# A change to a kernel

A Trainium2 kernel in Tile for eight cores. Each change is traced through the code before it is run; then its result is given, and at the end why.

## The inputs

From the reference program:

~~~python
D_MODEL = 2048
BATCH = 1
SEQ = 512
DEPTH = 1
CHUNK = 64
MEM_LEN = 256
EPS = 1e-6
GDN_HEAD_DIM = 128
GDN_WIDTH = D_MODEL // 2
GDN_HEADS = GDN_WIDTH // GDN_HEAD_DIM
CONV_WIDTH = 4
S5_WIDTH = D_MODEL // 2
S5_GROUP = 16
S5_GROUPS = S5_WIDTH // S5_GROUP
S5_STATE = 64
XA_HEADS = 4
XA_WIDTH = D_MODEL // 2
XA_HEAD_DIM = XA_WIDTH // XA_HEADS
N_BRANCHES = 3
IN_SPLITS = (3 * GDN_WIDTH, GDN_WIDTH, GDN_HEADS, GDN_HEADS, S5_WIDTH, S5_WIDTH, XA_WIDTH, XA_WIDTH, N_BRANCHES * D_MODEL)
kernel_name = 'hybrid_gdn_s5_memxattn_block'
_drawn_inputs = setup_float32
def setup_float32(seed: int = 0) -> dict:
    key = jax.random.key(0)
    ks = jax.random.split(key, 28)
    f32 = jnp.float32
    L, G, P = DEPTH, S5_GROUPS, S5_STATE
    def nrm(k, shape, scale):
        return jax.random.normal(k, shape, f32) * scale
    in_width = sum(IN_SPLITS)
    dt = jnp.exp(jax.random.uniform(ks[6], (L, GDN_HEADS), f32, math.log(1e-3), math.log(1e-1)))
    n_idx = jnp.arange(P, dtype=f32)
    return {
        'x': nrm(ks[0], (BATCH, SEQ, D_MODEL), 1.0),
        'mem': nrm(ks[1], (BATCH, MEM_LEN, D_MODEL), 1.0),
        'norm_g': 1.0 + nrm(ks[2], (L, D_MODEL), 0.02),
        'w_in': nrm(ks[3], (L, D_MODEL, in_width), D_MODEL ** -0.5),
        'conv_w': nrm(ks[4], (L, CONV_WIDTH, 3 * GDN_WIDTH), CONV_WIDTH ** -0.5),
        'gdn_a_log': jnp.log(jax.random.uniform(ks[5], (L, GDN_HEADS), f32, 1.0, 16.0)),
        'gdn_dt_bias': dt + jnp.log(-jnp.expm1(-dt)),
        'gdn_norm_g': 1.0 + nrm(ks[7], (L, GDN_HEAD_DIM), 0.02),
        's5_lambda_re': -0.5 + nrm(ks[8], (L, G, P), 0.01),
        's5_lambda_im': math.pi * n_idx + nrm(ks[9], (L, G, P), 0.01),
        's5_log_dt': jax.random.uniform(ks[10], (L, G), f32, math.log(1e-3), math.log(1e-1)),
        's5_b_re': nrm(ks[11], (L, G, P, S5_GROUP), (2 * S5_GROUP) ** -0.5),
        's5_b_im': nrm(ks[12], (L, G, P, S5_GROUP), (2 * S5_GROUP) ** -0.5),
        's5_c_re': nrm(ks[13], (L, G, S5_GROUP, P), (2 * P) ** -0.5),
        's5_c_im': nrm(ks[14], (L, G, S5_GROUP, P), (2 * P) ** -0.5),
        's5_d': nrm(ks[15], (L, S5_WIDTH), 1.0),
        's5_w_glu': nrm(ks[16], (L, S5_WIDTH, 2 * S5_WIDTH), S5_WIDTH ** -0.5),
        'mem_norm_g': 1.0 + nrm(ks[17], (L, D_MODEL), 0.02),
        'w_kv_mem': nrm(ks[18], (L, D_MODEL, 2 * XA_WIDTH), D_MODEL ** -0.5),
        'w_br_a': nrm(ks[19], (L, GDN_WIDTH, D_MODEL), GDN_WIDTH ** -0.5),
        'w_br_b': nrm(ks[20], (L, S5_WIDTH, D_MODEL), S5_WIDTH ** -0.5),
        'w_br_c': nrm(ks[21], (L, XA_WIDTH, D_MODEL), XA_WIDTH ** -0.5),
        'w_out': nrm(ks[22], (L, D_MODEL, D_MODEL), D_MODEL ** -0.5),
        'final_g': 1.0 + nrm(ks[23], (D_MODEL,), 0.02),
    }
def setup_float32(seed=0):
    import zlib
    import numpy as np
    out = dict(_drawn_inputs(seed))
    spreads = {}
    factors = {'norm_g': 5.057,
     'gdn_norm_g': 31.615,
     's5_lambda_re': 64.0,
     's5_lambda_im': 64.0,
     's5_log_dt': 64.0,
     's5_b_re': 64.0,
     's5_b_im': 64.0,
     's5_c_re': 64.0,
     's5_c_im': 64.0,
     'mem_norm_g': 8.0,
     'final_g': 8.274}
    for name, (base, spread) in spreads.items():
        noise = np.random.default_rng([zlib.crc32(name.encode()), seed]).standard_normal(out[name].shape)
        drawn = base * np.exp(spread * noise) if base else spread * noise
        out[name] = __import__('jax').numpy.asarray(drawn.astype(out[name].dtype))
    for name, factor in factors.items():
        out[name] = (out[name] * factor).astype(out[name].dtype)
    return out
def setup_inputs():
    return {k: jnp.asarray(v).astype(jnp.bfloat16) for k, v in setup_float32(0).items()}
~~~

## The kernel

This version passes the check below. Parts that the changes do not touch are left out, as marked.

~~~python
import numpy as np
import ml_dtypes
from concourse import bass, mybir
BF = mybir.dt.bfloat16
F32 = mybir.dt.float32
ALU = mybir.AluOpType
ACT = mybir.ActivationFunctionType
AX = ("core_a", "core_b", "hbm")
EPS = 1e-6
MAGIC = 12582912.0
DBG = False
SLACK = 0.45
TWO_PI = 6.283185307179586
def input_shard_spec():
    return {
        "gdn_a_log": (None, AX),
        "gdn_dt_bias": (None, AX),
        "s5_lambda_re": (None, AX, None),
        "s5_lambda_im": (None, AX, None),
        "s5_log_dt": (None, AX),
        "s5_b_re": (None, AX, None, None),
        "s5_b_im": (None, AX, None, None),
# ... lines 23 to 46 left out
def kernel(tc, ins, outs):
    nc = tc.nc
    T = nc.tensor
    clk = [0.0]
# ... lines 51 to 53 left out
    class Eng:
        def __init__(self, eng, key, base, per):
            self.eng, self.key, self.base, self.per = eng, key, base, per
        def __getattr__(self, name):
# ... lines 58 to 60 left out
            def call(*a, **k):
                n = 1
                for d in (a[0] if a else k["out"]).shape[1:]:
                    n *= d
                t = max(now[0], busy[self.key]) + self.base + n * self.per
                fn_ = a[2] if name == "activation" and len(a) > 2 else None
                if fn_ is not None and fn_ != ACT.Copy:
                    need = {ACT.Sin: 9, ACT.Ln: 5}.get(fn_, 0)
# ... lines 69 to 75 left out
    V = Eng(nc.vector, "V", 0.12, 0.001)
    S = Eng(nc.scalar, "S", 0.1, 0.0008)
    G = Eng(nc.gpsimd, "G", 0.48, 0.0012)
# ... lines 79 to 83 left out
    def pj(shape, name="pj", dt=F32):
        return ps.tile(shape, dt, name=name, tag="pj", bufs=3)
    def pt(shape, tag):
        return ps.tile(shape, F32, name="pj", tag=tag, bufs=2)
    held = {"tp": 0, "gd": 0}
    def free(tag):
        held[tag] -= 1
    def tp(shape, dt=F32, name="tp"):
        held["tp"] += 1
        return ps.tile(shape, dt, name=name, tag="tp", bufs=2)
    def gd(shape, dt=F32, name="gd"):
        held["gd"] += 1
        return ps.tile(shape, dt, name=name, tag="gd", bufs=2)
    def s5(shape, dt=F32, name="s5"):
        return ps.tile(shape, dt, name=name, tag="s5", bufs=1)
    def mm(out, lhsT, rhs, start=True, stop=True):
        n = 1
        for d in rhs.shape[1:]:
            n *= d
        clk[0] += max(n, 48) * 0.000516
        now[0] = max(now[0], clk[0] + 0.1)
        return T.matmul(out, lhsT=lhsT, rhs=rhs, start=start, stop=stop)
    def tr(out, in_, idn):
        clk[0] += 0.067
        now[0] = max(now[0], clk[0] + 0.1)
        return T.transpose(out, in_, idn)
    def bc(ap, shape):
        return ap.to_broadcast(shape)
    x = ins["x"][0]
    w_in = ins["w_in"][0]
    def f2(shape, dt, name):
        return sb.tile(shape, dt, name=name, tag="f2", bufs=8)
    def b1(shape, dt=BF, name="b1"):
        return sb.tile(shape, dt, name=name, tag="b1", bufs=16)
    g8 = lambda n: sb.tile([128, 8, 512], BF, name=n, tag="g8", bufs=6)
    uTk = [sb.tile([128, 8, 256], BF, name=f"uT{q}") for q in range(4)]
    gba = sb.tile([64, 8, 32], BF, name="gba")
    gm, gKV, gA, gY, gC, gB = g8("gm"), g8("gKV"), g8("gA"), g8("gY"), g8("gC"), g8("gB")
    ev, chains, pend = {}, [], []
    dq = [17.6]
    def gather(dst, src, key, dur=2.913):
        s = cc.sems[next(sem_i)]
        inc = cc.remote_dma_broadcast_einops(dst, src, remote_sem=s, repeat="R p f -> S p R f")
        cc.wait_inc(s, inc, acquire=[dst])
        dq[0] = max(dq[0], now[0] + 0.4) + dur
        ev[key] = dq[0] + 0.3
        if DBG: print("GATHER", key, round(now[0], 1), round(dq[0], 1))
    def loaded(key, dur):
        dq[0] = max(dq[0], now[0] + 1.5) + dur
        ev[key] = dq[0] + 0.9
        if DBG: print("LOAD", key, round(now[0], 1), round(dq[0], 1))
    def fence(ap):
        V.memset(ap, 0.0)
# ... lines 137 to 141 left out
    cb = sb.tile([128, cb_np.shape[1]], BF, name="cb")
    cbd = nc.inline_tensor(cb_np, name="cbc")
    ngr = sb.tile([32, 128], BF, name="ngr")
    xs = sb.tile([96, 2048], BF, name="xs", tag="xt", bufs=4)
    prow = sb.tile([32, 128], BF, name="prow")
    ldt2 = sb.tile([4, 2], BF, name="ldt2")
    T1 = sb.tile([128, 2, 8, 4, 2, 16], BF, name="T1", tag="xt", bufs=4)
    xm = sb.tile([128, 4, 512], BF, name="xm", tag="xt", bufs=4)
    Bd = sb.tile([128, 2, 4, 2, 16], BF, name="Bd")
    Kb = f2([128, 8, 128], BF, "Kb")
    pcv = sb.tile([32, 128], BF, name="pcv")
    warm = b1([128, 512], BF, "warm")
    pre = sb.tile([128, 2], F32, name="pre")
# ... lines 155 to 158 left out
    wba = sb.tile([128, 16, 16], BF, name="wba")
# ... lines 160 to 167 left out
    cf = sb.tile([128, cf_np.shape[1]], F32, name="cf")
# ... lines 169 to 171 left out
    bri = sb.tile([128, 2, 4, 16], BF, name="bri")
    cri = sb.tile([128, 2, 64], BF, name="cri")
# ... lines 174 to 178 left out
    def wload(col0, n, tag, bufs, src=w_in, name="w", key=None, dur=2.913, slot=None):
        w = slot if slot is not None else sb.tile([128, 16, n], BF, name=name, tag=tag, bufs=bufs)
        if key:
            fence(w[:, 0, 0:1])
        nc.sync.dma_start(out=w[:], in_=src[:, bass.ds(col0, n)].rearrange("(k p) n -> p k n", p=128))
        if key:
            loaded(key, dur)
        return w
    w1k, w2k = ("w128", 5), ("w256", 4)
    wk_ = wload(pid * 128 + 1024, 128, *w1k, name="wk_")
    wt_ = {"wq": sb.tile([128, 16, 128], BF, name="wq_", tag="w128", bufs=5)}
    def wq_load(h):
        nc.sync.dma_start(out=wt_["wq"][:, 8 * h:8 * h + 8, :],
                          in_=w_in[1024 * h:1024 * h + 1024, bass.ds(pid * 128, 128)].rearrange("(k p) n -> p k n", p=128))
    wq_load(0)
    conv_w = ins["conv_w"][0]
    one8 = sb.tile([128, 8], F32, name="one8")
# ... lines 196 to 199 left out
    al = sb.tile([128, 2], BF, name="al")
# ... lines 201 to 206 left out
    ones_bf = sb.tile([128, 1], BF, name="ones_bf")
    V.memset(ones_bf[:], 1.0)
    c128 = sb.tile([128, 1], BF, name="c128")
    V.memset(c128[:], 128.0)
    mh = sb.tile([128, 8], F32, name="mh")
    V.memset(mh[:], -0.5)
    pw = pj([128, 512], "warmp")
    gT = sb.tile([128, 32], F32, name="gT")
    ss = sb.tile([96, 2], F32, name="ss")
    rs = sb.tile([96, 1], F32, name="rs")
    xn = [f2([96, 1024], BF, f"xn{h}") for h in range(2)]
    sba = sb.tile([64, 8, 4], BF, name="sba")
    sm_ = b1([128, 16, 32], BF, "smem")
    sxs = []
    def start():
# ... lines 222 to 235 left out
        S.activation(xn[1][:], xs[:, 1024:2048], ACT.Copy, scale=rs[:])
        put("xn1", 0.0)
        now[0] = busy["V"]
        yield 1
# ... lines 240 to 264 left out
        for k in range(16):
            mm(pba[:], sxs[k // 4][:, k % 4, :], wba[:, k, :], k == 0, k == 15)
        put("t0", 0.1)
        yield 0.3
        pbv = pba[:].rearrange("p (q e) -> p e q", q=2)
# ... lines 270 to 273 left out
        for h in range(2):
            V.tensor_tensor(sm_[:, 8 * h:8 * h + 8, :], pxt[h][:, :, 64:96], bc(gT[:, 16 + 8 * h:24 + 8 * h].unsqueeze(2), [128, 8, 32]), ALU.mult)
        put("ba_sent", 0.0)
    def wslot():
        return sb.tile([128, 16, 128], BF, name="w128", tag="w128", bufs=5)
    uv = [t[:].rearrange("p r (k n) -> p r k n", k=4) for t in uTk]
    mv = gm[:].rearrange("p r (k n) -> p r k n", k=16)
    def u_all(k):
        return uv[k // 4][:, :, k % 4, :]
    def u_tile(k, t):
        return uv[k // 4][:, 2 * t:2 * t + 2, k % 4, :]
    ba = sb.tile([128, 4, 2], F32, name="ba")
    sm = lambda n, c, dt=F32: sb.tile([128, c], dt, name=n)
    def put(key, lat):
        if DBG: print("PUT", key, round(clk[0],1), round(now[0],1), {k: round(v,1) for k,v in busy.items()}, held)
        ev[key] = (now[0] if lat < 3 else now[0] + lat)
    def ok(key):
        if key[0] == "#":
            return held[key[1:]] < 2
        if key == "dma":
            return dq[0] <= clk[0] + 4.0
        return ev.get(key, 1e9) <= clk[0]
    def spawn(gen, lat, pr=5):
        chains.append([max(clk[0], now[0]) if lat < 2 else now[0] + lat, gen, pr])
        chains.sort(key=lambda c: c[2])
    def after(lat, fn):
        pend.append((max(now[0], clk[0]) + 0.05, fn))
    def run_pending():
        for item in sorted([i for i in pend if i[0] <= clk[0]], key=lambda i: i[0]):
            pend.remove(item)
            now[0] = clk[0]
            item[1]()
    def ready(c):
        if isinstance(c, tuple):
            return c[0] <= clk[0] and busy[c[1]] <= clk[0] + SLACK
        return ok(c) if isinstance(c, str) else c <= clk[0]
    def when(c):
        if isinstance(c, tuple):
            return max(c[0], busy[c[1]] - SLACK)
        if c == "dma":
            return dq[0] - 4.0
        return ev.get(c, 1e9) if isinstance(c, str) else c
    def step_chain():
        for c in chains:
            if ready(c[0]):
                now[0] = clk[0]
                r = next(c[1], None)
                if r is None:
                    chains.remove(c)
                else:
                    c[0] = r if isinstance(r, str) else now[0]
                    if isinstance(r, str) and r[0] == "@":
                        c[0] = (clk[0] if last[0] == r[1] else now[0] - 0.1, r[1])
                return True
        return False
    def run(dense):
        cur = []
        while dense or cur or chains or pend:
# ... lines 332 to 352 left out
            for d in dense:
                ts.append(max([ev.get(n, 1e9) for n in d[0]] or [0.0]))
            nxt = min(ts)
            assert nxt < 1e8, ("stuck", [c[0] for c in chains], [d[0] for d in dense])
            clk[0] = max(clk[0], nxt)
    def proj(w, rhs, c0, n, done, nk=16, chunk=1):
        def gen():
            p = pj([128, n])
            for k in range(nk):
                r = rhs(k)
                o = p[:].rearrange("p (r n) -> p r n", r=r.shape[1]) if len(r.shape) == 3 else p[:]
                mm(o, w()[:, k, c0:c0 + 128], r, k == 0, k == nk - 1)
                if k % chunk == chunk - 1 and k < nk - 1:
                    yield 1
            after(0.15, lambda: done(p))
        return gen
    s5v, gv, feat = {}, {}, {}
    clk[0] = now[0] = 9.4
    held.update(tp=0, gd=0)
    busy.update(V=12.1, S=12.3, G=14.3)
    def s5_pre():
        yield "par"
        par = sb.tile([128, 32], F32, name="par")
# ... lines 376 to 391 left out
        mg = sb.tile([128, 4, 9], F32, name="mg")
# ... lines 393 to 401 left out
        def frac(dst, src, tmp):
            V.tensor_scalar(tmp, src, MAGIC, MAGIC, ALU.add, ALU.subtract)
            V.tensor_tensor(dst, src, tmp, ALU.subtract)
# ... lines 405 to 412 left out
        ph = sb.tile([128, 2, 4, 73], F32, name="ph", tag="f2", bufs=8)
        pt = sb.tile([128, 2, 4, 73], F32, name="pt", tag="f2", bufs=8)
# ... lines 415 to 425 left out
        sc = sb.tile([128, 2, 4, 73], F32, name="sc")
# ... lines 427 to 437 left out
        Cb = sb.tile([128, 2, 2, 64], BF, name="Cb")
# ... lines 439 to 446 left out
        Ct = sb.tile([128, 2, 128], F32, name="Ct")
# ... lines 448 to 452 left out
        Pr, Pi = (sb.tile([128, 4, 9], F32, name=n) for n in ("Pr", "Pi"))
# ... lines 454 to 477 left out
        Bb = sb.tile([128, 2, 4, 16], F32, name="Bb")
# ... lines 479 to 510 left out
        LU = sb.tile([128, 2, 8, 128], BF, name="LU", tag="xt", bufs=4)
# ... lines 512 to 521 left out
        s5v["LU"] = LU
        put("LU", 0.0)
        E = sb.tile([128, 2, 4, 9, 32], BF, name="E", tag="xt", bufs=4)
        sh2 = [128, 2, 9, 32]
# ... lines 526 to 552 left out
        m8 = sb.tile([128, 2, 4, 64], F32, name="m8")
# ... lines 554 to 557 left out
        s5v.update(LU=LU, E=E, Kb=Kb, m8=m8, sc=sc, dcol=dcol)
        put("s5pre", 1.5)
    spawn(start(), 0.0, -1)
    spawn(s5_pre(), 0.0, 3.5)
    pcT = sb.tile([128, 32], F32, name="pcT")
    gn05 = sb.tile([128, 1], F32, name="gn05")
    zs = b1([128, 512], BF, "zsa")
    rqk = sb.tile([128, 8], F32, name="rqk")
    rq, rk = rqk[:, 0:4], rqk[:, 4:8]
    def conv_w_t():
        yield "u0"
        yield "#tp"
        pp = tp([128, 32], BF)
        tr(pp[:], pcv[:], ident[0:32, 0:32])
        yield 0.3
        yield "@V"
        V.tensor_copy(pcT[:], pp[:])
        free("tp")
        yield "@V"
        V.tensor_scalar(gn05[:], pcT[:, 12:13], 0.5, None, ALU.mult)
        put("pcT", 0.0)
    spawn(conv_w_t(), 0.5, 0)
    def conv(b, p):
        yield "pcT"
        pad = sb.tile([128, 515], BF, name=f"pad{b}", tag="pad", bufs=2)
# ... lines 583 to 603 left out
        if b == 2:
            put("v", 0.7)
            return
        yield 0.6
# ... lines 608 to 613 left out
        for c in range(4):
            mm(pnorm[:, c:c + 1], sq[:, c * 128:(c + 1) * 128], c128[:, 0:1] if b == 0 else ones_bf[:, 0:1])
        yield 0.2
        h = slice(4 * b, 4 * b + 4)
        yield "@V"
        V.tensor_scalar(rqk[:, h], pnorm[:], (512 if b == 0 else 4) * EPS, None, ALU.add)
        free("gd")
        yield "@G"
        G.tensor_tensor(rqk[:, h], rqk[:, h], mh[:, 0:4], ALU.pow)
        put("knorm" if b else "qnorm", 1.0)
    def decay():
        yield "ba"
# ... lines 626 to 700 left out
        gv.update(eg=eg, edm=edm, beta=beta, bv25=bv25, egr=egr)
        put("decay", 0.7)
        put("egr", 0.7)
    def gdn():
        yield "knorm"
# ... lines 706 to 710 left out
        edms = sb.tile([128, 4, 128], BF, name="edms", tag="b1", bufs=16)
# ... lines 712 to 720 left out
        def tok(src, nm):
            p = tp([128, 4, 128], BF)
            for c in range(4):
                tr(p[:, c, :], src[:, c * 128:(c + 1) * 128], ident)
            return p
        def scal(a):
            return bc(a.unsqueeze(2), [128, 4, 128])
        t4 = lambda n, dt=BF: sb.tile([128, 4, 128], dt, name=n, tag="b1", bufs=16)
# ... lines 729 to 759 left out
        U = t4("U")
# ... lines 761 to 764 left out
        def y2(n):
            return sb.tile([128, 2, 128], BF, name=n, tag="h2", bufs=12)
        sh2h = [128, 2, 128]
        YX = [None, None]
        def inverse(h):
            Y = y2("Y")
# ... lines 771 to 777 left out
            X = y2("X")
# ... lines 779 to 783 left out
            for li in range(6):
                Y, X = YX[h]
# ... lines 786 to 790 left out
                P = y2("P")
# ... lines 792 to 813 left out
                yield 0.5
            put(f"inv{h}", 0.0)
        spawn(inverse(0), 0.6, 0.8)
        spawn(inverse(1), 1.2, 0.8)
# ... lines 818 to 830 left out
        QK = t4("QK")
# ... lines 832 to 842 left out
        def Yc(c):
            return YX[c // 2][0][:, c % 2, :]
# ... lines 845 to 886 left out
        for c in range(4):
# ... lines 888 to 897 left out
            vn = sb.tile([128, 128], BF, name="vn", tag="vn", bufs=2)
# ... lines 899 to 902 left out
            if c < 3:
# ... lines 904 to 907 left out
                Sn = sb.tile([128, 128], BF, name="Sn", tag="Sn", bufs=2)
                if c:
                    yield "@V"
                    V.scalar_tensor_tensor(Sn[:], St[:], eg[:, 8 + c:9 + c], pS[:], ALU.mult, ALU.add)
                else:
                    yield "@V"
                    V.tensor_copy(Sn[:], pS[:])
# ... lines 915 to 922 left out
            S.activation(sb.tile([128, 128], BF, name="oj", tag="oj", bufs=2)[:], pO[:, c % 2], ACT.Square, accum_out=os4[:, c:c + 1])
            if c % 2:
                spawn(finish(c, pO), 0.6, 0.7)
    def s5_main():
        yield "LU"
        yield "xm"
        LU = s5v["LU"]
# ... lines 930 to 938 left out
        Vt = sb.tile([128, 2, 4, 64], F32, name="Vt", tag="f2", bufs=8)
# ... lines 940 to 955 left out
        gs = sb.tile([128, 2, 4, 64], F32, name="gs", tag="f2", bufs=8)
# ... lines 957 to 959 left out
        hp = sb.tile([128, 2, 4, 64], BF, name="hp")
# ... lines 961 to 999 left out
        ys = sb.tile([128, 512], F32, name="ys", tag="f2", bufs=8)
        yield "@V"
        V.scalar_tensor_tensor(ys[:], xb[:], dcol, pY5[:].rearrange("p n j -> p (n j)"), ALU.mult, ALU.add)
        y2 = sb.tile([128, 512], F32, name="y2", tag="f2", bufs=8)
# ... lines 1004 to 1013 left out
        yg = sb.tile([128, 512], BF, name="yg", tag="b1", bufs=16)
# ... lines 1015 to 1022 left out
    w2 = lambda n: sb.tile([128, 16, 256], BF, name=n, tag="w256", bufs=4)
    s_kv, s_q, s_zc = w2("wkv"), w2("wqa"), w2("wzc")
    uTh = sb.tile([128, 4, 4, 4, 64], BF, name="uTh", tag="w256", bufs=4)
    def u_half(k):
        return uTh[:, k // 4, :, k % 4, :]
    def m_all(k):
        return mv[:, :, k, :]
    def wbr_load(nm):
        w = sb.tile([128, 8, 256], BF, name=nm, tag="w128", bufs=5)
        fence(w[:, 0, 0:1])
        nc.sync.dma_start(out=w[:], in_=ins[nm][0].rearrange("(k p) n -> p k n", p=128))
        wt_[nm] = w
        loaded(nm, 1.57)
    fgb = sb.tile([128, 256], BF, name="fgb")
    def loads():
# ... lines 1038 to 1066 left out
        yield "q done"
        yield "dma"
        wgl = sb.tile([128, 8, 2, 128], BF, name="wgl", tag="w128", bufs=5)
        fence(wgl[:, 0, 0, 0:1])
        for q in range(2):
            nc.sync.dma_start(out=wgl[:, :, q, :], in_=ins["s5_w_glu"][0][:, bass.ds(pid * 128 + q * 1024, 128)].rearrange("(k p) n -> p k n", p=128))
            loaded("wgl", 1.456)
        wt_["gl"] = wgl
        yield "KVd"
        yield "dma"
        wt_["g0"] = wload(pid * 256 + 8208, 256, *w2k, name="wgt0", key="gw0", dur=3.15)
        yield "z done"
        yield "dma"
        wbr_load("w_br_a")
        yield "Qd"
        yield "dma"
        wt_["g2"] = wload(pid * 256 + 8208 + 4096, 256, *w2k, name="wgt2", key="gw2", dur=3.15)
        yield "v done"
        yield "xm"
        yield "dma"
        wbr_load("w_br_b")
        yield "dma"
        wbr_load("w_br_c")
        yield "ZCd"
        yield "dma"
        wt_["g1"] = wload(pid * 256 + 8208 + 2048, 256, *w2k, name="wgt1", key="gw1", dur=3.15)
        yield "dma"
        wo = sb.tile([128, 16, 256], BF, name="wo", tag="w256", bufs=4)
        fence(wo[:, 0, 0:1])
        nc.sync.dma_start(out=wo[:], in_=ins["w_out"][0].rearrange("(k p) n -> p k n", p=128))
        loaded("wo", 3.178)
        wt_["o"] = wo
        yield "dma"
        xr = f2([128, 4, 256], BF, "xr")
        wt_["xr"] = xr
        fence(xr[:, 0, 0:1])
        nc.sync.dma_start(out=xr[:], in_=x[:, bass.ds(pid * 256, 256)].rearrange("(t p) n -> p t n", p=128))
        nc.sync.dma_start(out=fgb[:], in_=ins["final_g"][:].unsqueeze(0).to_broadcast([128, 256]))
        loaded("xr", 1.0)
    spawn(loads(), 0.0, 2)
    kvs, qT, vm = (b1([128, 2, 256], BF, n) for n in ("kvs", "qT", "vm"))
    kv = f2([128, 2, 2, 256], BF, "kv")
    kT, vT = kv[:, 0], kv[:, 1]
    zcp = b1([128, 2, 256], F32, "zcp") if False else sb.tile([128, 2, 256], F32, name="zcp", tag="f2", bufs=8)
    oc = b1([128, 2, 256], BF, "oc")
    def kv_send():
        gather(gKV[:], kvs[:].rearrange("p a b -> p (a b)"), "gKV")
        yield "gKV"
        nc.sync.dma_start(out=kv[:].rearrange("p s a b -> p s (a b)"), in_=gKV[:, bass.ds(pair, 2), :])
        loaded("kv", 0.73)
        spawn(v_trans(), 1.0)
    def v_trans():
        yield "kv"
        yield "#tp"
        pvm = tp([128, 2, 256], BF)
        for m in range(2):
            for d in range(2):
                tr(pvm[:, m, d * 128:(d + 1) * 128], vT[:, d, m * 128:(m + 1) * 128], ident)
        yield 0.3
        yield "@S"
        S.copy(vm[:], pvm[:])
        free("tp")
        put("vm", 0.6)
    def attend():
        yield "vm"
        yield "#tp"
        psc = tp([128, 2, 256])
        for t in range(2):
            for d in range(2):
                mm(psc[:, t, :], qT[:, d, t * 128:(t + 1) * 128], kT[:, d, :], d == 0, d == 1)
        yield 0.3
        mx, nmx, sme = sm("mx", 2), sm("nmx", 2), sm("sme", 2)
        yield "@V"
        V.tensor_reduce(mx[:], psc[:], mybir.AxisListType.X, ALU.max)
        yield "@V"
        V.tensor_scalar(nmx[:], mx[:], -1.0 / 16, None, ALU.mult)
        yield 0.9
        pe = f2([128, 2, 256], F32, "pe")
        for t in range(2):
            yield "@S"
            S.activation(pe[:, t, :], psc[:, t, :], ACT.Exp, bias=nmx[:, t:t + 1], scale=1.0 / 16, accum_out=sme[:, t:t + 1])
        free("tp")
        yield 1.0
        yield "@V"
        V.reciprocal(sme[:], sme[:])
        pm = b1([128, 2, 256], BF, "pm")
        yield "@V"
        V.tensor_tensor(pm[:], pe[:], bc(sme[:].unsqueeze(2), [128, 2, 256]), ALU.mult)
        yield 0.9
        yield "#tp"
        ppT = tp([128, 2, 256], BF)
        for m in range(2):
            for t in range(2):
                tr(ppT[:, m, t * 128:(t + 1) * 128], pm[:, t, m * 128:(m + 1) * 128], ident)
        yield 0.3
        pmT = b1([128, 2, 256], BF, "pmT")
        yield "@S"
        S.copy(pmT[:], ppT[:])
        free("tp")
        yield "ZCd"
        yield 0.7
        yield "#tp"
        po = tp([128, 2, 256])
        for d in range(2):
            for m in range(2):
                mm(po[:, d, :], vm[:, m, d * 128:(d + 1) * 128], pmT[:, m, :], m == 0, m == 1)
        yield 0.2
        yield "@V"
        V.scalar_tensor_tensor(oc[:], po[:], 0.5, zcp[:], ALU.mult, ALU.mult)
        free("tp")
        gather(gC[:], oc[:].rearrange("p a b -> p (a b)"), "gC")
    def start_conv(b, key):
        def done(p):
            spawn(conv(b, p), 0.0, 1 if b else 2)
            put(key, 0.0)
        return done
    def z_done(p):
        tz = b1([128, 512], BF, "tza")
        S.activation(tz[:], p[:], ACT.Tanh, scale=0.5)
        def fin():
            V.scalar_tensor_tensor(zs[:], tz[:], 1.0, p[:], ALU.add, ALU.mult)
        after(0.6, fin)
        put("z done", 0.0)
    def xb_done(p):
        xb = f2([128, 512], F32, "xb")
        xbb = b1([128, 512], BF, "xbb")
        S.copy(xbb[:], p[:])
        S.copy(xb[:], p[:])
        s5v.update(xb=xb, xbb=xbb)
        def fin():
            for g in range(4):
                V.tensor_copy(xm[g * 32:g * 32 + 32, g, :], xbb[g * 32:g * 32 + 32, :])
            put("xm", 1.0)
        after(0.7, fin)
    def copy_to(dst, key=None, then=None):
        def done(p):
            S.copy(dst, p[:])
            if key:
                put(key, 0.0)
            if then:
                spawn(then(), 0.5)
        return done
    def zc_done(d):
        def done(p):
            tz = sb.tile([128, 256], BF, name="tzc", tag="tzc", bufs=2)
            S.activation(tz[:], p[:], ACT.Tanh, scale=0.5)
            def fin():
                V.scalar_tensor_tensor(zcp[:, d, :], tz[:], 1.0, p[:], ALU.add, ALU.mult)
                if d:
                    put("ZCd", 0.4)
            after(0.4, fin)
        return done
    def zb_done(p):
        tz = b1([128, 512], BF, "tzb")
        S.activation(tz[:], p[:], ACT.Tanh, scale=0.5)
        zb = f2([128, 512], F32, "zb")
        s5v["zb"] = zb
        def fin():
            V.scalar_tensor_tensor(zb[:], tz[:], 1.0, p[:], ALU.add, ALU.mult)
            put("zb", 0.6)
        after(0.6, fin)
    def glu0(p):
        tg = b1([128, 512], BF, "tg")
        S.activation(tg[:], p[:], ACT.Tanh, scale=0.25)
        def fin():
            zt = f2([128, 512], F32, "zt")
            V.scalar_tensor_tensor(zt[:], tg[:], 1.0, s5v["zb"][:], ALU.add, ALU.mult)
            s5v["zt"] = zt
            put("zt", 0.6)
        after(0.6, fin)
    def glu1(p):
        ob = b1([128, 512], BF, "ob")
        V.scalar_tensor_tensor(ob[:], p[:], 0.125, s5v["zt"][:], ALU.mult, ALU.mult)
        gather(gB[:], ob[:], "gB")
    out = outs[0][0]
    gt = sb.tile([128, 4, 3, 2, 128], BF, name="gt")
    mbt = sb.tile([128, 4, 2, 128], BF, name="mb")
    hb = [sb.tile([128, 129], F32, name=f"hb{t}") for t in range(3)] + [sb.tile([128, 256], BF, name="hb3")]
    sq3, gS3 = sb.tile([128, 2], F32, name="sq3"), sb.tile([128, 8, 2], F32, name="gS3")
    ep8, ep16 = sb.tile([128, 8], F32, name="ep8"), sb.tile([128, 16], F32, name="ep16")
    gCv = gC[:].rearrange("p r (d t) -> p r d t", d=2)
    tail = {}
    def open_tail():
        nonlocal coll, cc, sem_i
        coll.__exit__(None, None, None)
        tail["M"] = [sb.tile([128, 2, 8, 256], BF, name=f"gM{t}", tag="g8", bufs=6) for t in range(2)]
        tail["H"] = [sb.tile([128, 8, 129], F32, name=f"gH{t}", tag="xt", bufs=4) for t in range(3)]
        tail["H"].append(sb.tile([128, 2, 8, 128], BF, name="gH3", tag="xt", bufs=4))
        coll = tc.collective(replica_groups=groups, shared_outs=[t[:] for t in (*tail["M"], *tail["H"], gS3)], sems=11)
        cc, sem_i = coll.__enter__(), iter(range(11))
        V.memset(ep8[:, 0:8], 256 * EPS)
        V.memset(ep16[:], 128 * EPS)
    def gates(t, b):
        def gen():
            p = pj([128, 2, 128])
            for d in range(2):
                for k in range(16):
                    mm(p[:, d, :].rearrange("p (r n) -> p r n", r=2), wt_[f"g{b}"][:, k, d * 128:(d + 1) * 128], u_tile(k, t), k == 0, k == 15)
                    if k % 4 == 3:
                        if d and k == 15:
                            put(f"gi{t}{b}", 0.0)
                        yield 1
            def ev_():
                S.activation(gt[:, t, b], p[:], ACT.Tanh, scale=0.5)
                put(f"gt{t}{b}", 0.4)
            after(0.15, ev_)
        return gen
    mac = []
    def branches_ac(t):
        cs = slice(t * 128, t * 128 + 128)
        rhs = {0: lambda k: gA[:, k, cs],
               2: lambda k: gCv[:, (k // 2) * 2 + t // 2, k % 2, (t % 2) * 128:(t % 2) * 128 + 128]}
        def gen():
            if t % 2 == 0:
                mac.append(f2([128, 2, 2, 128], F32, "mac"))
            for d in range(2):
                p = pj([128, 2, 128])
                for i, b in enumerate((0, 2)):
                    for k in range(8):
                        mm(p[:, i, :], wt_[names[b]][:, k, d * 128:(d + 1) * 128], rhs[b](k), k == 0, k == 7)
                        if k % 4 == 3 and not (i and k == 7):
                            yield 1
                if d:
                    put(f"ai{t}", 0.0)
                yield 1
                def ev_(p=p, d=d):
                    tm = b1([128, 2, 128], F32, "tm")
                    V.scalar_tensor_tensor(tm[:], gt[:, t, 0:3:2, d, :], 1.0, p[:], ALU.add, ALU.mult)
                    V.tensor_tensor(mac[t // 2][:, t % 2, d, :], tm[:, 0], tm[:, 1], ALU.add)
                    if d:
                        put(f"ac{t}", 0.0)
                after(0.15, ev_)
        return gen
    names = ("w_br_a", "w_br_b", "w_br_c")
    def branch_b(t):
        cs = slice(t * 128, t * 128 + 128)
        def send(p, ds, key, dur):
            n = ds.stop - ds.start
            tm = b1([128, n, 128], F32, "tm")
            V.scalar_tensor_tensor(tm[:], gt[:, t, 1, ds], 1.0, p, ALU.add, ALU.mult)
            V.tensor_tensor(mbt[:, t, ds], tm[:], mac[t // 2][:, t % 2, ds], ALU.add)
            if "M" not in tail:
                open_tail()
            gather(tail["M"][t // 2][:, t % 2, :, 128 * ds.start:128 * ds.stop], mbt[:, t, ds].rearrange("p d n -> p (d n)"), key, dur)
        def gen():
            p = pt([128, 2, 128], "tp")
            for d in range(2):
                for k in range(8):
                    mm(p[:, d, :], wt_[names[1]][:, k, d * 128:(d + 1) * 128], gB[:, k, cs], k == 0, k == 7)
                if t == 3:
                    after(0.1, lambda d=d: send(p[:, d:d + 1, :], slice(d, d + 1), f"gM3{d}", 0.74))
                    yield 1
            yield 1
            if t < 3:
                after(0.15, lambda: send(p[:], slice(0, 2), f"gM{t}", 1.456))
        return gen
    def project(t):
        def gen():
            p = pt([128, 256], "gd")
            for k in range(16):
                mm(p[:], tail["M"][t // 2][:, t % 2, k // 2, (k % 2) * 128:(k % 2) * 128 + 128], wt_["o"][:, k, :], k == 0, k == 15)
                if k % 2 == 1 and k < 15:
                    yield 1
            def ev_():
                finish_cols(t, p, slice(0, 256), hb[t][:], tail["H"][t][:], 1.468, f"gH{t}")
                spawn(store(t), 0, 0)
            after(0.15, ev_)
        return gen
    def finish_cols(t, p, cs, hbt, dst, dur, key):
        n = cs.stop - cs.start
        last = t == 3
        hh = b1([128, n], F32, "hh")
        V.scalar_tensor_tensor(hh[:], p[:, 0:n], 0.5, wt_["xr"][:, t, cs], ALU.mult, ALU.add)
        t1 = now[0]
        acc = sq3[:, cs.start // 128:cs.start // 128 + 1] if last else hbt[:, n // 2:n // 2 + 1]
        S.activation(b1([128, n], BF, "hj")[:], hh[:], ACT.Square, accum_out=acc)
        t2, now[0] = now[0], t1
        V.scalar_tensor_tensor(hbt if last else hbt[:, 0:n // 2].bitcast(BF), hh[:], 2048 ** 0.5, fgb[:, cs], ALU.mult, ALU.mult)
        now[0] = max(now[0], t2)
        if last and cs.start:
            gather(gS3[:], sq3[:], "gS3", 0.05)
        gather(dst, hbt, key, dur)
    def project_last():
        for d in range(2):
            p = pt([128, 128], "tp")
            for k in [*range(0, 16, 2), *range(1, 16, 2)]:
                mm(p[:], tail["M"][1][:, 1, k // 2, (k % 2) * 128:(k % 2) * 128 + 128], wt_["o"][:, k, d * 128:d * 128 + 128], k == 0, k == 15)
            after(0.1, lambda p=p, d=d: finish_cols(3, p, slice(128 * d, 128 * d + 128), hb[3][:, 128 * d:128 * d + 128],
                                                    tail["H"][3][:, d], 0.74, f"gH3{d}"))
            yield 1
        spawn(store(3), 0, 0)
    def store(t):
        gH = tail["H"][t]
        gb = gH[:].bitcast(BF) if t < 3 else gH
        fs, fj = sb.tile([128, 1], F32, name="fs", tag="fs", bufs=4), sb.tile([128, 16], F32, name="fj", tag="fj", bufs=2)
        if t < 3:
            yield f"gH{t}"
            V.scalar_tensor_tensor(fj[:, 0:8], gH[:, :, 128], 1.0, ep8[:, 0:8], ALU.mult, ALU.add, accum_out=fs[:])
        else:
            yield "gS3"
            V.scalar_tensor_tensor(fj[:], gS3[:].rearrange("p r d -> p (r d)"), 1.0, ep16[:], ALU.mult, ALU.add, accum_out=fs[:])
        G.tensor_tensor(fs[:], fs[:], mh[:, 0:1], ALU.pow)
        yield 1.0
        if t == 3:
            yield "gH30"
            yield "gH31"
        if t < 3:
            t0 = max(now[0], busy["V"])
            V.tensor_scalar(gb[:, 0:6, 0:256], gb[:, 0:6, 0:256], fs[:], None, ALU.mult)
            busy["V"] = t0 + 0.6
            now[0] = clk[0]
            S.activation(gb[:, 6:8, 0:256], gb[:, 6:8, 0:256], ACT.Copy, scale=fs[:])
            loaded(f"out{t}", 1.556)
            nc.sync.dma_start(out=out[t * 128:(t + 1) * 128, :].rearrange("p (r n) -> p r n", r=8), in_=gb[:, :, 0:256])
            return
        fin = sb.tile([128, 8, 256], BF, name="fin", tag="g8", bufs=6)
        fv = fin[:].rearrange("p r (d n) -> p d r n", d=2)
        ov = out[384:512, :].rearrange("p (r n) -> p r n", r=8)
        V.tensor_scalar(fv[:, :, 0:6], gb[:, :, 0:6, 0:128], fs[:], None, ALU.mult)
        S.activation(fv[:, :, 6:8], gb[:, :, 6:8, 0:128], ACT.Copy, scale=fs[:])
        nc.sync.dma_start(out=ov[:, 0:6], in_=fin[:, 0:6])
        S.dma_start(out=ov[:, 6:8], in_=fin[:, 6:8])
    spawn(decay(), 1, 0.5)
    spawn(gdn(), 1, 0.8)
    spawn(s5_main(), 1, 3.6)
    for key, at in (("warm", 9.4),  ("x", 12.8), ("par", 13.4)):
        ev[key] = at
    w = lambda k: (lambda: wt_[k])
    wgl_ = [lambda q=q: wt_["gl"][:, :, q, :] for q in range(2)]
    gyk = lambda k: gY[:, k, :]
    def kq():
        ps_ = [pj([128, 512]) for _ in range(2)]
        for q in range(4):
            clk[0] = max(clk[0], ev[f"u{q}"])
            for i, w_ in enumerate((wk_, wt_["wq"])):
                if i and q == 2:
                    clk[0] = max(clk[0], ev["wq2"])
                for k in range(4 * q, 4 * q + 4):
                    mm(ps_[i][:].rearrange("p (r n) -> p r n", r=8), w_[:, k, :], u_all(k), k == 0, k == 15)
                    if k < 15:
                        yield 1
                if q == 3:
                    p = ps_[i]
                    after(0.15, (lambda i=i, p=p: start_conv(1 - i, "kq"[i] + " done")(p)))
                    yield 1
    def warm0():
        while clk[0] < ev.get("u0", 1e9) - 0.25:
            mm(pw[:, 0:256], warm[:, 0:128], warm[:, 0:256])
            clk[0] += 0.08
            yield 1
    dense = [
        (["warm"], warm0),
        (["u0"], kq),
        (["wz"], proj(w("wz"), u_all, 0, 512, z_done)),
        (["wxb"], proj(w("wxb"), u_all, 0, 512, xb_done)),
        (["wv"], proj(w("wv"), u_all, 0, 512, start_conv(2, "v done"))),
        (["gY", "zb"], proj(wgl_[1], gyk, 0, 512, glu0, nk=8), 1),
        (["gY", "zb"], proj(wgl_[0], gyk, 0, 512, glu1, nk=8), 1),
    ]
    def b_task(t):
        dense.append((["gB", f"ai{t}", f"gi{t}1", "w_br_b"], branch_b(t), 1))
    def ac_task(t):
        dense.append((["gA", "gC", f"gi{t}0", f"gi{t}2", "w_br_c"], branches_ac(t)) + ((1,) if t == 3 else ()))
    def pr_task(t):
        need = [f"gM{t}"] if t < 3 else ["gM30", "gM31"]
        dense.append((need + ["wo", "xr"], project(t) if t < 3 else project_last) + ((1,) if t < 2 else ()))
    for t in range(4):
        b_task(t)
    pr_task(0)
    pr_task(1)
    for t in range(4):
        ac_task(t)
    dense += [
        (["wK", "gm"], proj(w("kv"), m_all, 0, 256, copy_to(kvs[:, 0, :]))),
        (["wK"], proj(w("kv"), m_all, 128, 256, copy_to(kvs[:, 1, :], "KVd", kv_send))),
        (["wQ"], proj(w("q"), u_half, 0, 256, copy_to(qT[:, 0, :]))),
        (["wQ"], proj(w("q"), u_half, 128, 256, copy_to(qT[:, 1, :], "Qd", attend))),
        (["wZ"], proj(w("zc"), u_half, 0, 256, zc_done(0))),
        (["wZ"], proj(w("zc"), u_half, 128, 256, zc_done(1))),
        (["wzb"], proj(w("zb"), u_all, 0, 512, zb_done)),
    ]
    def gate_tasks(t, bs):
        for b in bs:
            dense.append(([f"gw{b}"], gates(t, b)))
    for t, bs in ((0, (0, 2, 1)), (1, (0, 2, 1)), (2, (0, 2, 1)), (3, (0, 2, 1))):
        gate_tasks(t, bs)
    for t in range(2, 4):
        pr_task(t)
    run(dense)
    coll.__exit__(None, None, None)
    man.__exit__(None, None, None)
    es.close()
~~~

## The check

Each version is built for the chip and then run in the instruction-level simulator with its race detector on. The run must end, and the outputs must be finite and agree with the reference within bounds. A version can fail by a data race, a semaphore race, a deadlock, NaN or inf, wrong values, a read of memory that it has not written, or a refusal by the build. The simulator fills memory that was never written with NaN and refuses most reads of bytes that still belong to an earlier tile. Tile gives a tile its slot at its first write; tiles of one tag take their slots in the order in which the code first writes them, while other ready work may be reordered; a deadlock over slots is found when the kernel is built. The race detector takes semaphore waits and drains, with what follows from them, as order. Queue order serves between TensorE's matmuls and transposes, except in the row-tile case below; on another engine it does not order a compute instruction's write after an earlier compute instruction's read, whatever the distance. It also counts as data races, when nothing orders them, two engines on one PSUM bank and 32-partition quadrant, reads included; two matmuls from different row tiles of one tiling mode into one bank and quadrant; and two Pool instructions in which different Q7 cores both read or both write the same 16 partitions, the cores being counted from each operand's start partition. A wait on an engine's compute instruction covers its earlier compute instructions. Most reads of SBUF or PSUM bytes last written under another tensor's name are refused, padding included.

## Change 1, to the kernel above

~~~diff
--- before.py
+++ after.py
@@ -1264,7 +1264,7 @@
                     mm(p[:, d, :].rearrange("p (r n) -> p r n", r=2), wt_[f"g{b}"][:, k, d * 128:(d + 1) * 128], u_tile(k, t), k == 0, k == 15)
                     if k % 4 == 3:
                         if d and k == 15:
-                            put(f"gi{t}{b}", 0.0)
+                            ev[f"gi{t}{b}"] = clk[0]
                         yield 1
             def ev_():
                 S.activation(gt[:, t, b], p[:], ACT.Tanh, scale=0.5)
@@ -1287,7 +1287,7 @@
                         if k % 4 == 3 and not (i and k == 7):
                             yield 1
                 if d:
-                    put(f"ai{t}", 0.0)
+                    ev[f"ai{t}"] = clk[0]
                 yield 1
                 def ev_(p=p, d=d):
                     tm = b1([128, 2, 128], F32, "tm")
@@ -1344,6 +1344,7 @@
         V.scalar_tensor_tensor(hbt if last else hbt[:, 0:n // 2].bitcast(BF), hh[:], 2048 ** 0.5, fgb[:, cs], ALU.mult, ALU.mult)
         now[0] = max(now[0], t2)
         if last and cs.start:
+            ev["fin"] = clk[0]
             gather(gS3[:], sq3[:], "gS3", 0.05)
         gather(dst, hbt, key, dur)
     def project_last():
@@ -1361,6 +1362,8 @@
         fs, fj = sb.tile([128, 1], F32, name="fs", tag="fs", bufs=4), sb.tile([128, 16], F32, name="fj", tag="fj", bufs=2)
         if t < 3:
             yield f"gH{t}"
+            if t == 2:
+                yield "fin"
             V.scalar_tensor_tensor(fj[:, 0:8], gH[:, :, 128], 1.0, ep8[:, 0:8], ALU.mult, ALU.add, accum_out=fs[:])
         else:
             yield "gS3"
~~~

### Trace

1. The hunks.
 - `gates`: `put(f"gi{t}{b}", 0.0)` becomes `ev[f"gi{t}{b}"] = clk[0]`. It is a build-time key; no tile, bank or semaphore is touched.
 - `branches_ac`: the same for `ai{t}`.
 - `finish_cols`: `ev["fin"] = clk[0]` is set when `last and cs.start`, before the `gS3` gather.
 - `store`: for t == 2, `yield "fin"` comes after `yield f"gH{t}"`. The V, G and S instructions and the DMA of store(2) move in emission order; operands and shapes stay.

2. Size of the shift for `gi` and `ai`. `put` with lat 0.0 stores `now[0]`, and each `mm` sets `now[0] = max(now[0], clk[0] + 0.1)`. The old key therefore lay at least 0.1 after `clk[0]`. The new key satisfies `ev.get(key, 1e9) <= clk[0]` at once. A consumer may be picked at the very next choice in `run`, whose choosing lines are left out.

3. Can a consumer's matmul read something not yet written because of this? `branch_b` matmuls read `w_br_b` and `gB`, both with keys of their own. `branches_ac` matmuls read `w_br_a`, `w_br_c`, `gA` and `gC`. None reads `gt` or `mac`, so TensorE may start earlier without harm. PSUM tiles come from `pj` (bufs 3) and `pt` with "tp" (bufs 2). Tile orders a reused slot behind its last reader.

4. Can a V instruction be emitted before its producer? In `branches_ac`, `ai{t}` is set, then comes `yield 1`, then `after(0.15, ev_)`. `send` reads `mac[t // 2][:, t % 2, ds]`, which `ev_` writes. `after` appends at `max(now, clk) + 0.05`, and `run_pending` emits in time order.
 - If the finished task resumes first, `ev_` is queued at about clk+0.05. `branch_b` with t = 0 then issues 16 matmuls of 128 columns (16 × 0.066 = 1.06) before its `send` is queued, so `ev_` comes first. A middle trip, t = 1, is the same.
 - For t = 3 eight matmuls (0.53) precede the first `send`, and the order holds again.
 - If `run` let the flagged `branch_b` overtake the suspended `branches_ac` until it ended, `send` would be queued before `ev_`, and the d = 1 half of `mac` would be read unwritten. Whether a flagged task overtakes at that yield, and which member of `cur` is resumed, lies in the omitted lines. The printed lines do not establish it, so this stays a possible fault.

5. The same question for `gi`. `gates` sets it at d = 1, k = 15, yields, then queues `ev_`, which writes `gt[:, t, b]`. `branches_ac` for t = 0 to 2 carries no flag. Its first `ev_` is queued after 16 matmuls (1.06) and a yield, behind the gate's entry if the gate resumes first. `branches_ac(3)` and all `branch_b` carry the flag, with the same dependence on the omitted loop as in step 4.

6. Can `yield "fin"` stall the build with `assert nxt < 1e8`? `fin` is set by `finish_cols(3, ..., slice(128, 256), ...)`, queued by `project_last` at d = 1. That task needs `gM30`, `gM31`, `wo` and `xr`, none produced by store(2). While store(2) waits, `dense` or `pend` keeps a finite time. If `fin` is already set when store(2) begins, it passes straight through. There is no cycle.

7. Slots after the move. `fs` has bufs 4 for four tiles. `fj` has bufs 2; each is written by one V instruction and never read later, so store(2) and store(3) may come in either order. `H` holds four tiles of `xt` with bufs 4, so the longer life of gH2 blocks no other H. `fin` in `g8` does not depend on store(2).

8. Tail semaphores. The takes from `sems=11` are gM0, gM1, gM2, gM30, gM31, gH0, gH1, gH2, gS3, gH30 and gH31: eleven, unchanged. Each gather keeps its own semaphore and its `wait_inc` with `acquire=[dst]`. store(2) sends nothing, so moving it changes no take.

9. Data order of the moved store(2). V and S scale disjoint slices, 0:6 and 6:8, of gH2, and the sync DMA then reads `gb[:, :, 0:256]`. V also reads column 128 in fp32, which is bf16 columns 256:258, outside the scaled range. The output rows 256 to 383 are written only here. Tile places the waits, as `fs` goes from V to G and back to V and S.

10. Weighing. The `fin` gate closes on every path: its producer does not depend on store(2), and the slots suffice. The riskiest access is the read of `mac` in `send`, closed by `ev_` being queued about one microsecond of matmuls earlier, provided the ended task is resumed first. The printed lines show no certain fault. The forecast is a pass, with a read of unwritten `mac` or `gt` as the chief alternative.

Verdict before the run: it passes the check (chance of passing: 62 in 100).

### Result

The version read memory that it had not written, or went out of bounds.

~~~text
concourse.bass_interp.WorkerFailure: Worker process crashed during simulation: 1 (exit code 1), 2 (exit code 1), 3 (exit code 1), 4 (exit code 1), 5 (exit code 1), 6 (exit code 1), 7 (exit code 1), 8 (exit code 1)
Worker 1 raised RuntimeError: Attempt to read data for sbuf tensor mac_1655 (id: 253) accessed memory that's potentially conflicting with
- Kb_124 (line 115, id: 25)
(The other workers' errors are in this exception's `raised`, and on stderr.)
~~~

## Why change 1 failed

Another version passed the same check. Against the failing version:

~~~diff
--- before.py
+++ after.py
@@ -1265,7 +1265,8 @@
                     if k % 4 == 3:
                         if d and k == 15:
                             ev[f"gi{t}{b}"] = clk[0]
-                        yield 1
+                        else:
+                            yield 1
             def ev_():
                 S.activation(gt[:, t, b], p[:], ACT.Tanh, scale=0.5)
                 put(f"gt{t}{b}", 0.4)
@@ -1286,16 +1287,14 @@
                         mm(p[:, i, :], wt_[names[b]][:, k, d * 128:(d + 1) * 128], rhs[b](k), k == 0, k == 7)
                         if k % 4 == 3 and not (i and k == 7):
                             yield 1
-                if d:
-                    ev[f"ai{t}"] = clk[0]
-                yield 1
                 def ev_(p=p, d=d):
                     tm = b1([128, 2, 128], F32, "tm")
                     V.scalar_tensor_tensor(tm[:], gt[:, t, 0:3:2, d, :], 1.0, p[:], ALU.add, ALU.mult)
                     V.tensor_tensor(mac[t // 2][:, t % 2, d, :], tm[:, 0], tm[:, 1], ALU.add)
-                    if d:
-                        put(f"ac{t}", 0.0)
                 after(0.15, ev_)
+                if d:
+                    ev[f"ai{t}"] = clk[0]
+                yield 1
         return gen
     names = ("w_br_a", "w_br_b", "w_br_c")
     def branch_b(t):
~~~

The cause is that the key `ai{t}` is announced before the work it stands for is queued. In `branches_ac` the failing version runs `ev[f"ai{t}"] = clk[0]`, then `yield 1`, and only on resumption `after(0.15, ev_)`. `ev_` writes `mac`.

At that yield the key already satisfies `ev.get(key, 1e9) <= clk[0]`, so the flagged `branch_b(t)` can be chosen. If it is also resumed first after its own yield, `send` is queued before `ev_`. It then reads `mac[t // 2][:, t % 2, ds]` where nothing has been written. `mac` and `Kb` share tag `f2`, so those bytes are still Kb's: the message. Which t it was cannot be told, as the choosing lines of `run` are not printed.

In the passing kernel `put` stored `now[0]`, at least 0.1 past `clk[0]` after an `mm`, so the key was not yet ready at that yield.

The repair queues `ev_` first, then sets the key, then yields: a cure. Its other hunk drops the yield between `gi{t}{b}` and the queuing of the gate's `ev_`, closing the same gap for `gt`. The rule comes from the code and the check's statement.

A chip would be harmed: the read is emitted before the write, so Tile has no write to make it wait for, and stale values enter the sum sent.

The trace in hindsight. Step 10 went wrong. Step 4 described the failing order exactly, "`send` would be queued before `ev_`", and rightly left it open as "a possible fault"; step 10 closed it with "provided the ended task is resumed first", an assumption never tested.

The printed code leaned the other way. The edit replaces a time at least 0.1 ahead by one ready immediately, step 2's own finding. `branch_b` carries a flag that `branches_ac(0..2)` lacks, and `yield 1` stands between the key and `after`. The 1.06 of matmuls gives no protection if the producer stays suspended: clock time passes without `ev_` being in `pend` at all.

Step 5 treated `gi` the same way. That second gap is real in the code, and the passing version no longer has it; no run shows it failing, since the message names `mac` only. Steps 6 to 9 on `yield "fin"` agree with the passing version, which keeps that hunk.

To carry over. When an edit makes a scheduling key ready at once, check that the instructions the consumer relies on are queued before the key is set, or after it with no yield between. An elapsed-time margin proves nothing while the producer is suspended.
